# A change to a kernel

A Trainium2 kernel in Tile. Each change is traced through the code before it is run; then its result is given, and at the end why.

## The inputs

From the reference program:

~~~python
D_MODEL = 1024
BATCH = 1
SEQ = 1024
DEPTH = 2
CTX_LEN = 256
GRID_W = 64
NORM_EPS = 1e-6
D_MIX = D_MODEL
RG_WIDTH = D_MIX // 4
SSD_WIDTH = D_MIX // 4
DA_WIDTH = D_MIX - RG_WIDTH - SSD_WIDTH
RG_HEADS = 4
RG_BLOCK = RG_WIDTH // RG_HEADS
RG_CONV = 4
RG_C = 8.0
SSD_HEADDIM = 64
SSD_HEADS = SSD_WIDTH // SSD_HEADDIM
SSD_GROUPS = 2
SSD_STATE = 64
SSD_CONV = 4
SSD_CHUNK = 128
SSD_XBC = SSD_WIDTH + 2 * SSD_GROUPS * SSD_STATE
DA_HEADS = 4
DA_HEAD_DIM = DA_WIDTH // (2 * DA_HEADS)
DA_V_DIM = 2 * DA_HEAD_DIM
ROPE_BASE = 10000.0
Q_BLOCK = 128
D_FF = ((8 * D_MODEL + 3 * 256 - 1) // (3 * 256)) * 256
IN_SIZES = (RG_WIDTH, RG_WIDTH, SSD_WIDTH, SSD_XBC, 2 * SSD_HEADS, DA_WIDTH, DA_WIDTH, DA_HEADS * DA_V_DIM)
D_IN = sum(IN_SIZES)
IN_OFFSETS = tuple(int(v) for v in np.cumsum(IN_SIZES)[:-1])
kernel_name = "hybrid_rglru_ssd_diffattn_dit_block"
F32 = jnp.float32
~~~

The reference program's inputs, by name, type and shape:

~~~text
x: float32 [1, 1024, 1024]
c: float32 [1, 1024]
ctx: float32 [1, 256, 1024]
c_ctx: float32 [1024]
w_mod: float32 [2, 1024, 6144]
b_mod: float32 [2, 6144]
norm1_g: float32 [2, 1024]
w_in: float32 [2, 1024, 2824]
rg_conv_w: float32 [2, 4, 256]
rg_conv_b: float32 [2, 256]
rg_w_a: float32 [2, 2, 4, 64, 64]
rg_b_a: float32 [2, 2, 256]
rg_w_x: float32 [2, 2, 4, 64, 64]
rg_b_x: float32 [2, 2, 256]
rg_lambda: float32 [2, 2, 256]
ssd_conv_w: float32 [2, 4, 512]
ssd_conv_b: float32 [2, 512]
ssd_dt_bias: float32 [2, 2, 4]
ssd_a_log: float32 [2, 2, 4]
ssd_d: float32 [2, 4]
ssd_norm_g: float32 [2, 256]
da_lambda: float32 [2, 4, 64]
da_subln_g: float32 [2, 128]
w_out: float32 [2, 1024, 1024]
norm2_g: float32 [2, 1024]
w_gate: float32 [2, 1024, 2816]
w_up: float32 [2, 1024, 2816]
w_down: float32 [2, 2816, 1024]
final_norm_g: float32 [1024]
~~~

## The kernel

This version passes the check below. Parts that the changes do not touch are left out, as marked.

~~~python
import math
from contextlib import ExitStack
import concourse.bass as bass
import concourse.tile as tile
from concourse import mybir
from concourse._compat import with_exitstack
F32 = mybir.dt.float32
F32R = mybir.dt.float32r
AF = mybir.ActivationFunctionType
ALU = mybir.AluOpType
AX = mybir.AxisListType
P = 128
DM = 1024
KD = 8
NCX = 256
NLAT = 1024
T = NCX + NLAT
DEPTH = 2
DFF = 2816
NF = DFF // P
EPS = 1e-6
RAWB, SPLB, ADAB = 2, 3, 2
TAILQ = 2
BLK = {"c": (0, 256), "a": (256, 512), "b": (768, 512)}
C_RGX, C_RGG, C_Z, C_XBC, C_DT, C_Q, C_K, C_V = 0, 256, 512, 768, 1280, 1288, 1800, 2312
LN_EXP = "natural_log_exp_and_others"
GAP = 3
LAT0 = NCX + GAP
PADW = NCX + GAP + NLAT + GAP
CVW = NCX + GAP + NLAT
SEGS = ((0, 0, 256), (256, LAT0, 512), (768, LAT0 + 512, 512))
R_BMOD, R_N1, R_N2, R_RCW, R_RCB, R_RBA, R_RBX, R_RLAM = 0, 48, 56, 64, 72, 74, 78, 82
R_SCW, R_SCB, R_SNG, R_SUB, NROW = 86, 102, 106, 108, 109
@with_exitstack
def kernel_body(ctx: ExitStack, tc: tile.TileContext, I, out, dbg=None):
    nc = tc.nc
    sy = nc.sync
    dve = nc.vector
    act = nc.scalar
    pool = nc.gpsimd
    pe = nc.tensor
    const = ctx.enter_context(tc.tile_pool(name="const", bufs=1))
    wp = ctx.enter_context(tc.tile_pool(name="wp", bufs=1))
    tmp = ctx.enter_context(tc.tile_pool(name="tmp", bufs=6))
    uid = [0]
    def nm(s):
        uid[0] += 1
        return f"{s}{uid[0]}"
    def open_pool(name, bufs=1, space=None, side=None):
        kw = {} if space is None else {"space": space}
        if side is not None:
            kw["side"] = side
        return tc.alloc_tile_pool(name=nm(name), bufs=bufs, reuse_waits="tile", **kw)
    PS = [None]
    def open_banks(n):
        PS[0] = open_pool("ps", n, bass.MemoryType.PSUM)
    def close_banks():
        PS[0].release()
    def bank(shape):
        return PS[0].tile(shape, F32, tag="b", name=nm("b"))
    def t2k(shape, dt=F32):
        return tmp.tile(shape, dt, tag="t", name=nm("t"))
    def mm3(o, wh, wl, xh, xl, first, last):
        pe.matmul(o, wh, xh, start=first, stop=False)
        pe.matmul(o, wh, xl, start=False, stop=False)
        pe.matmul(o, wl, xh, start=False, stop=last)
    rr = {}
    def turn(key, seq):
        rr[key] = rr.get(key, -1) + 1
        return seq[rr[key] % len(seq)]
    def split(hi, lo, src, lo_eng=None):
        act.copy(hi, src)
        (lo_eng or dve).tensor_tensor(lo, src, hi.bitcast(F32), ALU.subtract)
    def weave(dep, fill):
        need = 0
        for more in dep:
            need += more
            while need > 0:
                got = next(fill, None)
                if got is None:
                    break
                need -= got
    def run(gen):
        for _ in gen:
            pass
    def chain(*gens):
        for g in gens:
            yield from g
    def alternate(*gens):
        gens = list(gens)
        while gens:
            for g in list(gens):
                got = next(g, None)
                if got is None:
                    gens.remove(g)
                else:
                    yield got
    class Weights:
        def __init__(self):
            self.specs, self.raw, self.out = [], {}, {}
            self.i = self.nd = self.ns = 0
        def add(self, parts, shape, eng=None, scale=None):
            self.specs.append((parts, shape, eng, scale))
        def dma(self):
            while self.nd < len(self.specs) and self.nd < self.ns + RAWB:
                parts, shape = self.specs[self.nd][:2]
                t = wp.tile(shape, F32, tag="raw", name=nm("wr"), bufs=RAWB)
                for dst, src in parts:
                    sy.dma_start(t if dst is None else t[dst], src)
                self.raw[self.nd] = t
                self.nd += 1
        def prepare(self, upto):
            while self.ns < min(upto, len(self.specs)):
                self.dma()
                _, shape, eng, scale = self.specs[self.ns]
                t = self.raw.pop(self.ns)
                hi = wp.tile(shape, F32R, tag="hi", name=nm("wh"), bufs=SPLB)
                lo = wp.tile(shape, F32R, tag="lo", name=nm("wl"), bufs=SPLB)
                if scale is None:
                    split(hi, lo, t, turn("w", (dve, dve, pool)) if eng is None else eng)
                else:
                    act.activation(hi, t, AF.Copy, scale=scale)
                    dve.scalar_tensor_tensor(lo, t, scale, hi.bitcast(F32), ALU.mult, ALU.subtract)
                self.out[self.ns] = (hi, lo)
                self.ns += 1
            self.dma()
        def get(self):
            self.prepare(self.i + 1)
            self.i += 1
            return self.out.pop(self.i - 1)
        def ahead(self, n=1):
            self.prepare(self.i + n)
    W = Weights()
    def cols(w, c0, n=P):
        return w[:, c0:c0 + n].rearrange("(k p) f -> p k f", p=P)
    def preload(name):
        return tc.keep_in_program_order(act.preload_act_table_set(name))
    open_banks(7)
    hf = open_pool("hf", side="right")
    h = hf.tile([P, KD, T], F32, name=nm("h"))
    st0 = open_pool("st0", side="right")
    stx = open_pool("stx")
    XT0 = {}
    def load_in(i):
        src = I["ctx"][0, i * P:(i + 1) * P, :] if i < 2 else I["x"][0, (i - 2) * P:(i - 1) * P, :]
        XT0[i] = stx.tile([P, DM], F32, name=nm("xt"))
        sy.dma_start(XT0[i], src)
    def tr_in(i):
        for q in range(2):
            ps = bank([P, 4, P])
            for j in range(4):
                pe.transpose(ps[:, j, :], XT0[i][:, (4 * q + j) * P:(4 * q + j + 1) * P], ident)
            (dve.tensor_copy if q else act.copy)(h[:, 4 * q:4 * q + 4, i * P:(i + 1) * P], ps)
    load_in(0)
    load_in(1)
    cr = const.tile([16, P], F32, name="cr")
    ident = const.tile([P, P], F32, name="ident")
# ... lines 158 to 160 left out
    cm = const.tile([P, 2, P], F32, name="cm")
# ... lines 162 to 164 left out
    M_LE, M_GE = cm[:, 0, :], cm[:, 1, :]
    gtr = const.tile([P, P], F32R, name="gtr")
    ltr = const.tile([P, P], F32R, name="ltr")
    ohr = const.tile([P, 2, P], F32R, name="ohr")
    oh = t2k([P, 2, P])
    ones = const.tile([P, P], F32, name="ones")
    epsc = const.tile([P, 1], F32, name="epsc")
# ... lines 172 to 193 left out
    cst = const.tile([P, KD, 32], F32, name="cst")
# ... lines 195 to 205 left out
    modT = [const.tile([P, 2, 48], F32, name=nm("mod")) for _ in range(DEPTH)]
    A1 = [const.tile([P, 2, 8], F32, name=nm("A1")) for _ in range(DEPTH)]
    A2 = [const.tile([P, 2, 8], F32, name=nm("A2")) for _ in range(DEPTH)]
    ADA = {"dma": 0, "i": 0}
    ADA_STEPS = [(l, g, half, k) for l in range(DEPTH) for g in range(3) for half in range(2) for k in range(KD)]
    def adaln_dma(upto, pl=None):
        while ADA["dma"] < min(upto, len(ADA_STEPS)):
            l, g, half, k = ADA_STEPS[ADA["dma"]]
            t = (pl or wp).tile([P, 4, 256], F32, tag="ada", name=nm("aw"), bufs=12 if pl else ADAB)
            src = I["w_mod"][l][k * P:(k + 1) * P, 2048 * g:2048 * (g + 1)].rearrange("p (j n) -> p j n", j=4)
            sy.dma_start(t, src[:, :, 256 * half:256 * half + 256])
            ADA["w", ADA["dma"]] = t
            ADA["dma"] += 1
    def adaln_step(upto, pl=None):
# ... lines 220 to 226 left out
        if k == 0:
            ADA[0] = PS[0].tile([P, 256], F32, tag="ada", name=nm("ada"), bufs=1)
        ps = ADA[0]
# ... lines 230 to 248 left out
    def sect(l, i, b, d):
        v = 1 if b == "c" else 0
        return modT[l][:, v, 8 * i + d:8 * i + d + 1]
    def dram(shape, name):
        return tc.dram_tile(shape, F32, name=nm(name))
    def norm_add(acc, h, b, d):
        s0, n = BLK[b]
        if d == 0:
            act.activation(acc, h[:, d, s0:s0 + n], AF.Square)
        else:
            sq = t2k([P, n])
            act.activation(sq, h[:, d, s0:s0 + n], AF.Square)
            dve.tensor_tensor(acc, acc, sq, ALU.add)
    def new_acc(b):
        return tmp.tile([P, BLK[b][1]], F32, tag="nacc", name=nm("nacc"), bufs=1)
    def norm(h, b, A, Sh, x, acc=None, pl=None):
        s0, n = BLK[b]
        ps = bank([P, n])
        if pl is None:
            pe.matmul(ps, ones, acc, start=True, stop=True)
            rstd = tmp.tile([P, n], F32, tag="nrs", name=nm("nrs"), bufs=1)
        else:
            for d in range(KD):
                sq = t2k([P, n])
                act.activation(sq, h[:, d, s0:s0 + n], AF.Square)
                pe.matmul(ps, ones, sq, start=(d == 0), stop=(d == KD - 1))
            rstd = pl.tile([P, n], F32, name=nm("nrs")) if b == "b" else tmp.tile([P, n], F32, tag={"c": "nacc", "a": "nrs"}[b], name=nm("nrs"), bufs=1)
            yield 0
        act.activation(rstd, ps, AF.Ln, scale=1.0 / DM, bias=epsc)
        act.activation(rstd, rstd, AF.Exp, scale=-0.5)
        yield 0
        if callable(x):
            x = x()
        for d in range(KD):
            t = t2k([P, n])
            if d % 2:
                dve.scalar_tensor_tensor(t, h[:, d, s0:s0 + n], A(d), rstd, ALU.mult, ALU.mult)
                act.activation(x[0][:, d, :], t, AF.Identity, bias=Sh(d))
                dve.scalar_tensor_tensor(x[1][:, d, :], t, Sh(d), x[0][:, d, :].bitcast(F32), ALU.add, ALU.subtract)
            else:
                pool.tensor_tensor(t, h[:, d, s0:s0 + n], rstd, ALU.mult)
                act.activation(x[0][:, d, :], t, AF.Identity, scale=A(d), bias=Sh(d))
                act.activation(t, t, AF.Identity, scale=A(d), bias=Sh(d))
                dve.tensor_tensor(x[1][:, d, :], t, x[0][:, d, :].bitcast(F32), ALU.subtract)
            yield 1.2
    def norm1(l, h, b, x, acc=None, pl=None):
        v = 1 if b == "c" else 0
        return norm(h, b, lambda d: A1[l][:, v, d:d + 1], lambda d: sect(l, 0, b, d), x, acc, pl)
    def norm2(l, h, b, x, acc=None):
        v = 1 if b == "c" else 0
        return norm(h, b, lambda d: A2[l][:, v, d:d + 1], lambda d: sect(l, 3, b, d), x, acc)
    def new_x(xp, b):
        n = BLK[b][1]
        return (xp.tile([P, KD, n], F32R, tag="xh" + b, name=nm("xh")),
                xp.tile([P, KD, n], F32R, tag="xl" + b, name=nm("xl")))
    def proj(w, X, b):
        n = BLK[b][1]
        ps = bank([P, n])
        for k in range(KD):
            mm3(ps, w[0][:, k, :], w[1][:, k, :], X[b][0][:, k, :], X[b][1][:, k, :], k == 0, k == KD - 1)
        W.ahead()
        return ps
    def ptime(b):
        return BLK[b][1] * 24 * 0.417e-3
    def unit(X, blks, evac, done=None, ada=0):
        w = W.get()
        for b in blks:
            evac(b, proj(w, X, b))
            adaln_step(ada)
            yield ptime(b)
        if done is not None:
            done()
    def silu2(dst, ps):
        t = t2k([P, ps.shape[-1]])
        act.activation(t, ps, AF.Tanh, scale=0.5)
        dve.scalar_tensor_tensor(dst, t, 1.0, ps, ALU.add, ALU.mult)
    for l in range(DEPTH):
        last = l == DEPTH - 1
        w_in = I["w_in"][l]
        def wcol(w, c0, eng=None, scale=None):
            W.add([(None, cols(w, c0))], [P, KD, P], eng, scale)
# ... lines 330 to 342 left out
        for hd in range(4):
            wcol(w_in, C_K + hd * P, dve)
            wcol(w_in, C_Q + hd * P, None, 0.125)
        for b in ("ab" if last else "cab"):
            for d in range(KD):
                wcol(I["w_out"][l], d * P)
        for fp in range(NF // 2):
# ... lines 350 to 352 left out
            for fi in range(2):
                f = 2 * fp + fi
                W.add([(None, I["w_down"][l][f * P:(f + 1) * P, :])], [P, DM])
    hD = dram([P, KD, T], "hD")
    prm_rows = [stx.tile([NROW, P], F32, name=nm("pr")) for _ in range(DEPTH)]
    rows = ((R_BMOD, "b_mod", "(r p) -> r p"), (R_N1, "norm1_g", "(r p) -> r p"), (R_N2, "norm2_g", "(r p) -> r p"),
# ... lines 359 to 363 left out
    def load_row(n):
        for _ in range(n):
            if small:
                l, r0, name, how = small.pop(0)
                src = I[name][l].rearrange(how, p=P)
                sy.dma_start(prm_rows[l][r0:r0 + src.shape[0], :], src)
# ... lines 370 to 377 left out
    def stats(b):
        s0, n = BLK[b]
        for i in range(s0 // P, (s0 + n) // P):
            tr_in(i)
        next(pend[b])
        next(pend[b])
    preload(LN_EXP)
    X = {}
    pend = {b: norm1(0, h, b, lambda b=b: X[b], None, st0) for b in "cab"}
    stats("c")
    for _ in range(4):
        adaln_step(16, stx)
    stats("a")
    for l in range(DEPTH):
        ps = bank([P, P])
        pe.transpose(ps[:, 0:NROW], prm_rows[l], ident[0:NROW, 0:NROW])
        t = const.tile([P, NROW], F32, name=nm("prm"))
# ... lines 395 to 403 left out
    stats("b")
    sy.dma_start(hD, h)
    stx.release()
    xp = open_pool("x")
    for b in "cab":
        X[b] = new_x(xp, b)
    run(pend["c"])
    run(pend["a"])
    for l in range(DEPTH):
        b8 = const.tile([P, 2, 8], F32, name=nm("b8"))
# ... lines 414 to 418 left out
        dk = const.tile([P, 2], F32, name=nm("dk"))
# ... lines 420 to 426 left out
        lw = const.tile([P, 4], F32, name=nm("lw"))
# ... lines 428 to 436 left out
    for l in range(DEPTH):
        t = prmT[l]
        d = {}
        half = const.tile([P, NROW], F32, name=nm("hf"))
        dve.tensor_scalar(half, t, 0.5, None, ALU.mult)
        d["half"] = half
        ca = const.tile([P, 2, 4], F32, name=nm("ca"))
# ... lines 444 to 450 left out
        gs = const.tile([P, 1], F32, name=nm("gs"))
        dve.tensor_scalar(gs, t[:, R_SUB:R_SUB + 1], 1.0 - lam_init, None, ALU.mult)
        d["gs"] = gs
        par.append(d)
    pend = pend["b"]
    for l in range(DEPTH):
        last = l == DEPTH - 1
        pt = prmT[l]
        half = par[l]["half"]
        ca = par[l]["ca"]
        ob = "ab" if last else "cab"
        mixD = [dram([P, T], "mix") for _ in range(8)]
        qD = [dram([P, T], "q") for _ in range(4)]
# ... lines 464 to 470 left out
        for n_, s_ in (("raw", [P, 10, 8]), ("dt", [P, 10, 8]), ("a", [P, 10, 8]), ("ah", [P, 10, 8]), ("al", [P, 10, 8]),
                       ("w", [P, 2, 10, 4]), ("dec", [P, 10, 4])):
            dtp[n_] = dtpool.tile(s_, F32, name=nm("dt" + n_))
        adhr = dtpool.tile([P, 10, 8], F32R, name=nm("adhr"))
        rgp = [open_pool("rg0"), None]
        def rgt(tag, bufs=1, w=CVW):
            return rgp[0 if tag in ("pad", "xc", "G") else 1].tile([P, w], F32, tag=tag, name=nm(tag), bufs=bufs)
        def conv_unit(wcol, bcol, cw, then, tag="cv"):
# ... lines 479 to 482 left out
            def evac(b, ps):
                s0, n = BLK[b]
                o = 2 + (s0 if b == "c" else s0 + GAP)
                act.copy(pad[:, o:o + n], ps)
            def done():
                cv = rgt(tag)
                act.activation(cv, pad[:, 0:CVW], AF.Identity, scale=cw[:, wcol(0):wcol(0) + 1], bias=cw[:, bcol:bcol + 1])
                for j in range(1, 4):
                    dve.scalar_tensor_tensor(cv, pad[:, j:j + CVW], cw[:, wcol(j):wcol(j) + 1], cv, ALU.mult, ALU.add)
                then(cv)
            return unit(X, "cab", evac, done)
        RGS = {}
        def rgx_unit(ch):
            return conv_unit(lambda j: R_RCW + 2 * j + ch, R_RCB + ch, pt, lambda cv: RGS.__setitem__(("x", ch), cv), "xc")
        def rgg_unit(ch):
            G = rgt("G")
            RGS["g", ch] = G
            def evac(b, ps):
                s0, n = BLK[b]
                o = s0 if b == "c" else s0 + GAP
                act.activation(G[:, o:o + n], ps, AF.Gelu_apprx_tanh)
            return unit(X, ob, evac)
        def xbc_unit(c4):
            def then(cv):
                t = rgt("ct")
                act.activation(t, cv, AF.Tanh)
                dve.scalar_tensor_tensor(t, t, 1.0, cv, ALU.add, ALU.mult)
                sy.dma_start(xbcD[:, c4, 0:NCX], t[:, 0:NCX])
                sy.dma_start(xbcD[:, c4, NCX:T], t[:, LAT0:CVW])
            return conv_unit(lambda j: R_SCW + 4 * j + c4, R_SCB + c4, half, then)
        def z_unit(c2):
            def evac(b, ps):
                s0, n = BLK[b]
                zt = t2k([P, n])
                silu2(zt, ps)
                sy.dma_start(zD[:, c2, s0:s0 + n], zt)
            return unit(X, ob, evac)
        def rglru(ch):
            xc = RGS["x", ch]
            G = RGS["g", ch]
            bd = {}
            for d in range(2):
                for wi, wn in enumerate(("rg_w_a", "rg_w_x")):
                    t = rgt(f"bd{d}{wi}", 1, P)
                    pool.memset(t, 0.0)
                    for hh in range(2):
                        sy.dma_start(t[64 * hh:64 * hh + 64, 64 * hh:64 * hh + 64], I[wn][l, d, 2 * ch + hh])
                    bd[d, wi] = t
            H = []
            yield 4
            for d in range(2):
                R, IX, A, Q = rgt("R"), rgt("I"), rgt("A"), rgt("Q")
                pool.memset(R[:, NCX:LAT0], 0.0)
                pool.memset(IX[:, NCX:LAT0], 0.0)
                for wi, dst, rb in ((0, R, R_RBA), (1, IX, R_RBX)):
                    for _, o, n in SEGS:
                        ps = bank([P, n])
                        pe.matmul(ps, bd[d, wi], xc[:, o:o + n], start=True, stop=True)
                        act.activation(dst[:, o:o + n], ps, AF.Tanh, scale=0.5, bias=half[:, rb + 2 * d + ch:rb + 2 * d + ch + 1])
                cc = 2 * d + ch
                yield 2.5
                act.activation(A, R, AF.Exp, scale=ca[:, 0, cc:cc + 1], bias=ca[:, 0, cc:cc + 1])
                act.activation(R, R, AF.Tanh, scale=ca[:, 1, cc:cc + 1], bias=ca[:, 1, cc:cc + 1])
                pool.tensor_tensor(Q, A, A, ALU.mult)
                yield 2.5
                dve.scalar_tensor_tensor(IX, IX, 1.0, xc, ALU.add, ALU.mult)
                yield 2.5
                dve.scalar_tensor_tensor(Q, Q, 1.0, R, ALU.add, ALU.mult)
                act.activation(Q, Q, AF.Sqrt)
                yield 2.5
                dve.scalar_tensor_tensor(IX, Q, 0.5, IX, ALU.mult, ALU.mult)
                hd = rgt("H") if d == 0 else R
                rev = (lambda a: a) if d == 0 else (lambda a: a[:, ::-1])
                dve.tensor_tensor_scan(rev(hd[:, 0:NCX]), rev(A[:, 0:NCX]), rev(IX[:, 0:NCX]), 0.0, ALU.mult, ALU.add)
                he = hd[:, NCX - 1:NCX] if d == 0 else hd[:, 0:1]
                yield 2.5
                dve.tensor_tensor_scan(rev(hd[:, LAT0:CVW]), rev(A[:, LAT0:CVW]), rev(IX[:, LAT0:CVW]), he, ALU.mult, ALU.add)
                H.append(hd)
                yield 2.5
            for s0, o, n in ((0, 0, NCX), (NCX, LAT0, NLAT)):
                if last and s0 == 0:
                    continue
                pool.tensor_tensor(H[0][:, o:o + n], H[0][:, o:o + n], H[1][:, o:o + n], ALU.add)
                pool.tensor_tensor(H[0][:, o:o + n], H[0][:, o:o + n], G[:, o:o + n], ALU.mult)
                sy.dma_start(mixD[ch][:, s0:s0 + n], H[0][:, o:o + n])
        def v_half(hv):
            w4 = [W.get(), W.get()]
            n = 256 if hv else 264
            for j in range(10):
                b = "c" if j < 2 else ("a" if j < 6 else "b")
                o = j * P - BLK[b][0]
                ps = bank([P, n])
                for k in range(KD):
                    mm3(ps, X[b][0][:, k, o:o + P], X[b][1][:, k, o:o + P],
                        w4[k // 4][0][:, k % 4, :], w4[k // 4][1][:, k % 4, :], k == 0, k == KD - 1)
                W.ahead()
                vt = t2k([P, 256])
                act.copy(vt, ps[:, 0:256])
                if hv == 0:
                    dve.tensor_copy(dtp["raw"][:, j, :], ps[:, 256:264])
                else:
                    adaln_step(ada0)
                sy.dma_start(vD[j * P:(j + 1) * P, 256 * hv:256 * hv + 256], vt)
                yield 2.65
        u = alternate(rgx_unit(0), rgg_unit(0))
        weave(pend, g_lim(u, 4))
        run(u)
        if l == 0:
            st0.release()
        hf.release()
        rgp[1] = open_pool("rg1")
        def lazy(*fs):
            for f in fs:
                yield from f()
        weave(rglru(0), f1 := lazy(*[(lambda c=c: xbc_unit(c)) for c in (2, 3, 0, 1)]))
        run(f1)
        run(rgx_unit(1))
        run(rgg_unit(1))
        weave(rglru(1), f2 := lazy(lambda: v_half(0), lambda: z_unit(0), lambda: z_unit(1)))
        run(f2)
        dtraw, dtv, adt, adh, adl, wdt, dec = (dtp[k] for k in ("raw", "dt", "a", "ah", "al", "w", "dec"))
        def ssd(sp):
            def st(shape, tag, bufs=1, dt=F32, p=sp):
                return p.tile(shape, dt, tag=tag, name=nm(tag), bufs=bufs)
            dve.tensor_tensor(dtraw, dtraw, bc8[l][:, 0:1, :].to_broadcast([P, 10, 8]), ALU.add)
            softplus(dtv.rearrange("p j c -> p (j c)"), dtraw.rearrange("p j c -> p (j c)"), [P, 80])
            dve.tensor_tensor(adt, dtv, bc8[l][:, 1:2, :].to_broadcast([P, 10, 8]), ALU.mult)
            act.copy(adhr, adt)
            act.copy(adh, adhr.bitcast(F32))
            dve.tensor_tensor(adl, adt, adh, ALU.subtract)
            yield 5
            pw = bank([P, 2, 10, 4])
            pe.matmul(pw[:, 0], gtr.bitcast(F32), adt[:, :, 0:4], start=True, stop=True)
            pe.matmul(pw[:, 1], ltr.bitcast(F32), adt[:, :, 4:8], start=True, stop=True)
            act.activation(wdt, pw, AF.Exp)
            for d in range(2):
                dve.tensor_tensor(wdt[:, d], wdt[:, d], dtv[:, :, 4 * d:4 * d + 4], ALU.mult)
            pd = bank([P, 10, 4])
            pe.matmul(pd, ohr.bitcast(F32)[:, 0, :], adt[:, :, 0:4], start=True, stop=False)
            pe.matmul(pd, ohr.bitcast(F32)[:, 1, :], adt[:, :, 4:8], start=False, stop=True)
            act.activation(dec, pd, AF.Exp)
            Hent = st([P, 10, 256], "He")
            pool.memset(Hent[0:64, 0, :], 0.0)
            pool.memset(Hent[64:128, 1, :], 0.0)
            XIN, XT, BWS, OTH = {}, {}, {}, {}
            def load_x(j):
                XIN[j] = st([P, 4, P], "xin", 4)
                sy.dma_start(XIN[j], xbcD[:, :, j * P:(j + 1) * P])
            def x_tok(j, n):
                ps = bank([P, n, P])
                for i in range(n):
                    pe.transpose(ps[:, i, :], XIN[j][:, i, :], ident)
                XT[j] = st([P, n, P], "xt", 3)
                act.copy(XT[j], ps)
            pa = open_pool("ssda")
            Sall = pa.tile([P, 10, 256], F32, name=nm("Sall"))
            load_x(0)
            load_x(1)
            for it in range(12):
                if it < 10:
                    if it + 2 < 10:
                        load_x(it + 2)
                    x_tok(it, 3)
                if 0 <= it - 2 < 10:
                    j = it - 2
                    ps = bank([P, 4, 64])
                    for hh in range(4):
                        pe.matmul(ps[:, hh, :], BWS[j][:, hh, :, :].rearrange("p d n -> p (d n)"),
                                  XT[j][:, hh // 2, 64 * (hh % 2):64 * (hh % 2) + 64], start=True, stop=True)
                    act.copy(Sall[:, j, :].rearrange("p (h q) -> p h q", h=4), ps)
                if 0 <= it - 1 < 10:
                    j = it - 1
                    BW = st([P, 4, 2, 64], "BW", 2, p=pa)
                    BWS[j] = BW
                    bv = XT[j][:, 2, :].rearrange("p (g n) -> p g n", g=2)
                    for d in range(2):
                        for g in range(2):
                            pool.tensor_tensor(BW[:, 2 * g:2 * g + 2, d, :],
                                               bv[:, g:g + 1, :].to_broadcast([P, 2, 64]),
                                               wdt[:, d, j, 2 * g:2 * g + 2][:, :, None].to_broadcast([P, 2, 64]), ALU.mult)
                yield 2.2
            orders = (list(range(10)), [1, 0] + list(range(9, 1, -1)))
            for s in range(9):
# ... lines 666 to 672 left out
                if s % 3 == 2:
                    yield 2.6
            pa.release()
            pb = open_pool("ssdb")
            cbd = []
            for i in range(2):
                t = pb.tile([P, 2, P], F32, name=nm("cbd"))
                pool.memset(t, 0.0)
                cbd.append(t)
            js = list(range(2 if last else 0, 10))
            nj = len(js)
            def b0(j):
                load_x(j)
                t0 = j * P
                Cd = st([P, 2, P], "Cd", 3, p=pb)
                csrc = xbcD[:, 3, t0:t0 + P].rearrange("(g n) t -> n g t", n=64)
                sy.dma_start(Cd[0:64], csrc)
                sy.dma_start(Cd[64:128], csrc)
                cb = cbd[j % 2]
                sy.dma_start(cb[0:64, 0, :], xbcD[0:64, 3, t0:t0 + P])
                sy.dma_start(cb[64:128, 1, :], xbcD[64:128, 3, t0:t0 + P])
                OTH["Cd", j] = Cd
            def b1(j):
                x_tok(j, 2)
                gp = bank([P, 2, P])
                pe.matmul(gp, XIN[j][:, 2, :], cbd[j % 2], start=True, stop=True)
                OTH["gp", j] = gp
                for d in range(2):
                    mk = (M_LE, M_GE)[d][:, None, :].to_broadcast([P, 4, P])
                    for n_, sc in (("amh", adh), ("aml", adl)):
                        t = st([P, 4, P], f"{n_}{d}", 1, F32R, p=pb)
                        pool.tensor_tensor(t, mk, sc[:, j, 4 * d:4 * d + 4][:, :, None].to_broadcast([P, 4, P]), ALU.mult)
                        OTH[n_, d, j] = t
            def b2(j):
                E = []
# ... lines 708 to 720 left out
                CE = st([P, 4, P], "CE", 1, p=pb)
# ... lines 722 to 733 left out
                    dve.tensor_tensor(E[0][:, 2 * g:2 * g + 2, :], E[0][:, 2 * g:2 * g + 2, :], gp[:, g:g + 1, :].to_broadcast([P, 2, P]), ALU.mult)
                OTH["M", j], OTH["CE", j] = E[0], CE
            def b3(j):
                t0 = j * P
                zt = st([P, 2, P], "z", 2, p=pb)
                sy.dma_start(zt, zD[:, :, t0:t0 + P])
                y = st([P, 2, P], "y", 2, p=pb)
                yp = bank([P, 2, 2, P])
                for g in range(2):
                    pe.matmul(yp[:, g], XT[j][:, g, :], OTH["M", j][:, 2 * g:2 * g + 2, :], start=True, stop=False)
                    pe.matmul(yp[:, g], Hent[:, j, P * g:P * g + P], OTH["CE", j][:, 2 * g:2 * g + 2, :], start=False, stop=True)
                for g in range(2):
                    for hh in range(2):
                        r = slice(64 * hh, 64 * hh + 64)
                        dve.scalar_tensor_tensor(y[r, g, :], XIN[j][r, g, :], dsk[l][r, g:g + 1], yp[r, g, hh, :], ALU.mult, ALU.add)
                dve.scalar_tensor_tensor(y, y, 0.5, zt, ALU.mult, ALU.mult)
                sq = st([P, 2, P], "sq", 1, p=pb)
                act.activation(sq, y, AF.Square)
                OTH["y", j], OTH["sq", j] = y, sq
            def b4(j):
                y = OTH["y", j]
                np_ = bank([P, 2, P])
                pe.matmul(np_, ones, OTH["sq", j], start=True, stop=True)
                rs = st([P, 2, P], "rs", 1, p=pb)
                act.activation(rs, np_, AF.Ln, scale=1.0 / P, bias=epsc)
                act.activation(rs, rs, AF.Exp, scale=-0.5)
                for g in range(2):
                    dve.scalar_tensor_tensor(y[:, g, :], y[:, g, :], pt[:, R_SNG + g:R_SNG + g + 1], rs[:, g, :], ALU.mult, ALU.mult)
                    sy.dma_start(mixD[2 + g][:, j * P:(j + 1) * P], y[:, g, :])
            b0(js[0])
            for it in range(nj + 3):
                if it + 1 < nj:
                    b0(js[it + 1])
                if 0 <= it - 3 < nj:
                    b4(js[it - 3])
                if 0 <= it - 2 < nj:
                    b3(js[it - 2])
                yield 2.6
                if 0 <= it - 1 < nj:
                    b2(js[it - 1])
                if it < nj:
                    b1(js[it])
                yield 2.6
            pb.release()
        def qk_unit(hd, isq):
            dst = (qD if isq else kD)[hd]
            def evac(b, ps):
                s0, n = BLK[b]
                y = t2k([P, n])
                if b == "c":
                    act.copy(y, ps)
                else:
                    o = s0 - NCX
                    rt = t2k([P, n])
                    dve.stream_shuffle(rt, ps, [i ^ 16 for i in range(32)])
                    dve.tensor_tensor(y, ps, cosT[:, o:o + n], ALU.mult)
                    pool.tensor_tensor(rt, rt, sinT[:, o:o + n], ALU.mult)
                    dve.tensor_tensor(y, y, rt, ALU.add)
                sy.dma_start(dst[:, s0:s0 + n], y)
            yield from unit(X, "ab" if (isq and last) else "cab", evac, None, ada0)
        rgp[1].release()
        rgp[0].release()
        rope = open_pool("rope")
        cosT = rope.tile([P, NLAT], F32, name=nm("cos"))
        sinT = rope.tile([P, NLAT], F32, name=nm("sin"))
        sy.dma_start(cosT, I["k_rope"][:, 0, :])
        sy.dma_start(sinT, I["k_rope"][:, 1, :])
        sp = open_pool("ssd")
        preload(LN_EXP)
        qk_units = [(lambda a=a, q=q: qk_unit(a, q)) for a in range(4) for q in (False, True)]
        f3 = lazy(lambda: v_half(1), *qk_units[:-TAILQ])
        weave(ssd(sp), f3)
        run(f3)
        sp.release()
        at0 = open_pool("att0", side="right")
        AT = {}
        def att(shape, tag, bufs=1, dt=F32, pl=None):
            return (pl or AT[1]).tile(shape, dt, tag=tag, name=nm(tag), bufs=bufs)
        AT[0] = at0
        HD = {}
        def prep(hd):
            q0 = NCX if last else 0
            eng = dve if hd == 0 else pool
            pl = AT[hd % 2]
            D = HD[hd] = {}
            def load(c, isq):
                t0 = q0 if isq else 0
                raw = D[c, isq] = att([P, T], "raw", 2, F32, at0)
                src = (qD if isq else kD)[hd][64 * c:64 * c + 64, t0:T]
                sy.dma_start(raw[0:64, t0:T], src)
                sy.dma_start(raw[64:128, t0:T], src)
            def first():
                for n in ("kh", "kl", "qs"):
                    D[n] = att([P, 2, T], n, 1, F32R, pl)
                load(0, False)
                load(1, False)
            def split_k(c):
                split(D["kh"][:, c, :], D["kl"][:, c, :], D[c, False], eng)
                load(c, True)
            def split_q(c):
                raw, qs = D[c, True][:, q0:T], D["qs"][:, c, q0:T]
                act.copy(qs, raw)
                eng.tensor_tensor(qs[64:128], raw[64:128], qs[64:128].bitcast(F32), ALU.subtract)
            def load_v():
                D["vt"] = att([P, 10, P], "v", 1, F32, pl)
                sy.dma_start(D["vt"], vD[:, hd * P:(hd + 1) * P].rearrange("(j p) d -> p j d", p=P))
            return [first, lambda: split_k(0), lambda: split_k(1), lambda: split_q(0), lambda: split_q(1), load_v]
        units = []
        for hd in range(4):
            units += [(hd, qb, qt) for qb in range(1, 5) for qt in range(2)]
            if not last:
                units.append((hd, 0, 1))
        per = len(units) // 4
        U = {}
        def nkey(qb):
            return NCX if qb == 0 else T
        def qk(i, c):
            hd, qb, qt = units[i]
            D = HD[hd]
            nk = nkey(qb)
            if c == 0:
                U[i] = dict(m=att([P, 4], "m", 3), l=att([P, 4], "l", 3), p=[])
            u = U[i]
            if qb == 0:
                if c == 1:
                    return
                parts = [(t, cc, t * P) for t in range(2) for cc in range(2)]
            else:
                parts = [(qt, c, qb * 256 + qt * P)]
            n = len(parts)
            s = sps.tile([P, n, nk], F32, tag="s", name=nm("s"))
            for a, (_, cc, tq) in enumerate(parts):
                for k0 in range(0, nk, 512):
                    w = min(512, nk - k0)
                    pe.matmul(s[:, a, k0:k0 + w], D["qs"][:, cc, tq:tq + P], D["kh"][:, cc, k0:k0 + w], start=True, stop=False)
                    pe.matmul(s[:, a, k0:k0 + w], D["qs"][:, cc, tq:tq + P], D["kl"][:, cc, k0:k0 + w], start=False, stop=True)
            dve.tensor_reduce(u["m"][:, c:c + n], s, AX.X, ALU.max, negate=True)
            pt_ = {cc: att([P, n // 2 * nk if n > 1 else nk], *(("p1", 3) if cc else ("p0", 4))) for cc in {cc for _, cc, _ in parts}}
            for a, (_, cc, _) in enumerate(parts):
                p = pt_[cc][:, a // 2 * nk:(a // 2 + 1) * nk]
                act.activation(p, s[:, a, :], AF.Exp, bias=u["m"][:, c + a:c + a + 1], accum_out=u["l"][:, c + a:c + a + 1])
                u["p"].append(p)
        def weigh(i):
            u = U[i]
            n = len(u["p"])
            dve.reciprocal(u["l"][:, 0:n], u["l"][:, 0:n])
            for a in range(1, n, 2):
                p = u["p"][a]
                pool.tensor_scalar(p, p, u["l"][:, a:a + 1], nlam[l], ALU.mult, ALU.mult)
        def combine(i):
            u = U[i]
            for a in range(0, len(u["p"]), 2):
                p0, p1 = u["p"][a:a + 2]
                dve.scalar_tensor_tensor(p0, p0, u["l"][:, a:a + 1], p1, ALU.mult, ALU.add)
# ... lines 888 to 901 left out
        def pv(i, part):
            hd, qb, _ = units[i]
            nch = nkey(qb) // P
            if part == 0:
                HD["o", hd, qb] = bank([P, 256])
            op = HD["o", hd, qb]
            for j in range(nch // 2 * part, nch // 2 * (part + 1)):
                pe.matmul(op, HD[hd]["vt"][:, j, :], HD["w", hd, qb][:, j, :], start=(j == 0), stop=(j == nch - 1))
            if part == 1:
                o = att([P, 256], "o", 3)
                dve.tensor_copy(o, op)
                HD["o", hd, qb] = o
# ... lines 914 to 920 left out
                return
            if part == 1:
                sp_ = bank([P, 256])
                pe.matmul(sp_, ones, HD["s", hd, qb], start=True, stop=True)
                rs = att([P, 256], "rs", 2)
                act.activation(rs, sp_, AF.Ln, scale=1.0 / P, bias=epsc)
                act.activation(rs, rs, AF.Exp, scale=-0.5)
                HD["r", hd, qb] = rs
                return
            rs = HD["r", hd, qb]
            dve.scalar_tensor_tensor(o, o, par[l]["gs"], rs, ALU.mult, ALU.mult)
            sy.dma_start(mixD[4 + hd][:, qb * 256:(qb + 1) * 256], o)
        todo = prep(0)
        todo.pop(0)()
        for _ in lazy(*qk_units[-TAILQ:]):
            if todo:
                todo.pop(0)()
        for f in todo:
            f()
        rope.release()
        dtpool.release()
        xp.release()
        close_banks()
        AT[1] = open_pool("att1")
        sps = open_pool("sps", 2, bass.MemoryType.PSUM)
        open_banks(2)
        preload(LN_EXP)
        todo = []
        nu = len(units)
        def isu(i):
            return 0 <= i < nu
        def second(i):
            return isu(i) and units[i][2] == 1
        for s in range(nu + 7):
            if s < nu and s % per == 0 and units[s][0] < 3:
                todo = prep(units[s][0] + 1)
            if isu(s - 3):
                trans(s - 3, 0)
            if isu(s - 1):
                weigh(s - 1)
            if second(s - 5):
                subln(s - 5, 0)
            if isu(s):
                qk(s, 0)
            if isu(s - 2):
                combine(s - 2)
            if isu(s - 3):
                trans(s - 3, 1)
            if second(s - 4):
                pv(s - 4, 0)
            if isu(s):
                qk(s, 1)
            if isu(s - 3):
                trans(s - 3, 2)
            if second(s - 4):
                pv(s - 4, 1)
            if second(s - 5):
                subln(s - 5, 1)
            if second(s - 6):
                subln(s - 6, 2)
            if todo:
                todo.pop(0)()
        AT[1].release()
        at0.release()
        close_banks()
        sps.release()
        open_banks(7)
        xp = open_pool("x")
        hf = open_pool("hf", side="right")
        h = hf.tile([P, KD, T], F32, name=nm("h"))
        ACC = {}
        def load_mix(b):
            s0, n = BLK[b]
            sy.dma_start(h[:, :, s0:s0 + n], hD[:, :, s0:s0 + n])
            mx = new_x(xp, b)
            for k in range(KD):
                mr = t2k([P, n])
                sy.dma_start(mr, mixD[k][:, s0:s0 + n])
                split(mx[0][:, k, :], mx[1][:, k, :], mr, (dve, pool)[k % 2])
            return {b: mx}
        def outproj(b, mx):
            s0, n = BLK[b]
            ACC[b] = None
            acc = None
            for d in range(KD):
                w = W.get()
                ps = proj(w, mx, b)
                yield ptime(b)
                dve.scalar_tensor_tensor(h[:, d, s0:s0 + n], ps, sect(l, 2, b, d), h[:, d, s0:s0 + n], ALU.mult, ALU.add)
                if acc is None:
                    acc = ACC[b] = new_acc(b)
                norm_add(acc, h, b, d)
        X2 = {}
        pend = None
        for b in ob:
            mx = load_mix(b)
            g = outproj(b, mx)
            if pend is not None:
                next(g)
                weave(pend, g)
            run(g)
            X2[b] = new_x(xp, b)
            pend = norm2(l, h, b, X2[b], ACC[b])
        hid = {}
        hp = open_pool("hid", side="right")
        def gate_up(fi, blks):
            wg, wu = W.get(), W.get()
            for b in blks:
                s0, n = BLK[b]
                g = proj(wg, X2, b)
                u = proj(wu, X2, b)
                s = t2k([P, n])
                silu2(s, g)
                dve.scalar_tensor_tensor(s, s, 0.5, u, ALU.mult, ALU.mult)
                hh = hp.tile([P, n], F32R, tag=f"hh{fi}{b}", name=nm("hh"))
                hl = hp.tile([P, n], F32R, tag=f"hl{fi}{b}", name=nm("hl"))
                split(hh, hl, s)
                hid[fi, b] = (hh, hl)
                if not last:
                    adaln_step(96)
                yield 2 * ptime(b)
        def down(b, wd, acc=False):
            s0, n = BLK[b]
            for d in range(KD):
                ps = bank([P, n])
                if d == 2:
                    W.ahead()
                for fi in range(2):
                    mm3(ps, wd[fi][0][:, d * P:(d + 1) * P], wd[fi][1][:, d * P:(d + 1) * P],
                        hid[fi, b][0], hid[fi, b][1], fi == 0, fi == 1)
                yield ptime(b) / 4
                dve.scalar_tensor_tensor(h[:, d, s0:s0 + n], ps, sect(l, 5, b, d), h[:, d, s0:s0 + n], ALU.mult, ALU.add)
                if acc:
                    if d == 0:
                        ACC[b] = new_acc(b)
                    norm_add(ACC[b], h, b, d)
        for fp in range(NF // 2):
            end = fp == NF // 2 - 1
            for fi in range(2):
                g = gate_up(fi, ob)
                if pend is not None:
                    early = [next(g) for _ in range(len(ob) - 1)] if False else None
                    weave(pend, g_lim(g, len(ob) - 1))
                    pend = None
                run(g)
            wd = [W.get(), W.get()]
            if not end:
                for b in ob:
                    run(down(b, wd))
            elif not last:
                X = {}
                for b in ob:
                    g = down(b, wd, True)
                    if pend is not None:
                        weave(pend, g)
                    run(g)
                    X[b] = new_x(xp, b)
                    if b == "c":
                        preload(LN_EXP)
                    pend = norm1(1, h, b, X[b], ACC[b])
            else:
                for b in ob:
                    run(down(b, wd))
        hp.release()
        if not last:
            hD = dram([P, KD, T], "hD")
            sy.dma_start(hD, h)
    gr = wp.tile([P, DM], F32, tag="raw", name=nm("gr"), bufs=RAWB)
    sy.dma_start(gr, I["final_norm_g"].partition_broadcast(P))
    for j in range(2, 10):
        ps2 = []
        ss = t2k([P, 4])
# ... lines 1093 to 1102 left out
        o = wp.tile([P, DM], F32, tag="hi" if j % 2 else "lo", name=nm("fo"), bufs=SPLB)
# ... lines 1104 to 1107 left out
    hf.release()
    xp.release()
    close_banks()
    in_order(tc, ("Pool",))
def in_order(tc, engines):
    info = mybir.DependencyInfo(mybir.DependencyClass.NoSync, mybir.DependencyReason.DATA)
    prev = {}
    for i in list(tc.nc.cur_bb.bb.instructions):
        e = str(i.engine).split(".")[-1]
        if e not in engines or "Tile" in type(i).__name__:
            continue
        if e in prev:
            tc.add_manual_dep(i, prev[e], info, reason="program order")
        prev[e] = i.name
def g_lim(g, n):
    for _ in range(n):
        got = next(g, None)
        if got is None:
            return
        yield got
_INS = ['x', 'c', 'ctx', 'c_ctx', 'w_mod', 'b_mod', 'norm1_g', 'w_in', 'rg_conv_w', 'rg_conv_b', 'rg_w_a', 'rg_b_a',
        'rg_w_x', 'rg_b_x', 'rg_lambda', 'ssd_conv_w', 'ssd_conv_b', 'ssd_dt_bias', 'ssd_a_log', 'ssd_d',
# ... lines 1130 to 1147 left out
def kernel(**inputs):
# ... lines 1149 to 1157 left out
    for name, a in given.items():
        arrays[f"in_{name}_dram"] = a
        aps[name] = nc.dram_tensor(f"in_{name}_dram", a.shape, _mybir.dt.from_np(a.dtype), kind="ExternalInput").ap()
    out = nc.dram_tensor("out_0_dram", (1, NLAT, DM), F32, kind="ExternalOutput").ap()
# ... lines 1162 to 1166 left out
~~~

## The check

Each version is built for the chip and then run in the instruction-level simulator with its race detector on. The run must end, and the outputs must be finite and agree with the reference within bounds. A version can fail by a data race, a semaphore race, a deadlock, NaN or inf, wrong values, a read of memory that it has not written, or a refusal by the build. The simulator fills memory that was never written with NaN and refuses most reads of bytes that still belong to an earlier tile. Tile gives a tile its slot at its first write; tiles of one tag take their slots in the order in which the code first writes them, while other ready work may be reordered; a deadlock over slots is found when the kernel is built.

## Change 1, to the kernel above

~~~diff
--- before.py
+++ after.py
@@ -21,6 +21,7 @@
 EPS = 1e-6
 RAWB, SPLB, ADAB = 2, 3, 2
 TAILQ = 2
+SHARE = (0.9, 0.9)
 BLK = {"c": (0, 256), "a": (256, 512), "b": (768, 512)}
 C_RGX, C_RGG, C_Z, C_XBC, C_DT, C_Q, C_K, C_V = 0, 256, 512, 768, 1280, 1288, 1800, 2312
 LN_EXP = "natural_log_exp_and_others"
@@ -71,10 +72,10 @@
     def split(hi, lo, src, lo_eng=None):
         act.copy(hi, src)
         (lo_eng or dve).tensor_tensor(lo, src, hi.bitcast(F32), ALU.subtract)
-    def weave(dep, fill):
+    def weave(dep, fill, share=1.0):
         need = 0
         for more in dep:
-            need += more
+            need += more * share
             while need > 0:
                 got = next(fill, None)
                 if got is None:
@@ -585,7 +586,8 @@
                 sy.dma_start(vD[j * P:(j + 1) * P, 256 * hv:256 * hv + 256], vt)
                 yield 2.65
         u = alternate(rgx_unit(0), rgg_unit(0))
-        weave(pend, g_lim(u, 4))
+        run(g_lim(u, 2 - last))
+        weave(pend, g_lim(u, 2))
         run(u)
         if l == 0:
             st0.release()
@@ -802,7 +804,7 @@
         preload(LN_EXP)
         qk_units = [(lambda a=a, q=q: qk_unit(a, q)) for a in range(4) for q in (False, True)]
         f3 = lazy(lambda: v_half(1), *qk_units[:-TAILQ])
-        weave(ssd(sp), f3)
+        weave(ssd(sp), f3, SHARE[l])
         run(f3)
         sp.release()
         at0 = open_pool("att0", side="right")
@@ -989,22 +991,24 @@
         hf = open_pool("hf", side="right")
         h = hf.tile([P, KD, T], F32, name=nm("h"))
         ACC = {}
+        MX = {}
         def load_mix(b):
             s0, n = BLK[b]
-            sy.dma_start(h[:, :, s0:s0 + n], hD[:, :, s0:s0 + n])
-            mx = new_x(xp, b)
+            mx = MX[b] = new_x(xp, b)
             for k in range(KD):
                 mr = t2k([P, n])
                 sy.dma_start(mr, mixD[k][:, s0:s0 + n])
                 split(mx[0][:, k, :], mx[1][:, k, :], mr, (dve, pool)[k % 2])
-            return {b: mx}
-        def outproj(b, mx):
+                if k == 0:
+                    sy.dma_start(h[:, :, s0:s0 + n], hD[:, :, s0:s0 + n])
+                yield 0
+        def outproj(b):
             s0, n = BLK[b]
             ACC[b] = None
             acc = None
             for d in range(KD):
                 w = W.get()
-                ps = proj(w, mx, b)
+                ps = proj(w, MX, b)
                 yield ptime(b)
                 dve.scalar_tensor_tensor(h[:, d, s0:s0 + n], ps, sect(l, 2, b, d), h[:, d, s0:s0 + n], ALU.mult, ALU.add)
                 if acc is None:
@@ -1012,13 +1016,16 @@
                 norm_add(acc, h, b, d)
         X2 = {}
         pend = None
-        for b in ob:
-            mx = load_mix(b)
-            g = outproj(b, mx)
+        run(load_mix(ob[0]))
+        for i, b in enumerate(ob):
+            side = [load_mix(ob[i + 1])] if i + 1 < len(ob) else []
             if pend is not None:
-                next(g)
-                weave(pend, g)
-            run(g)
+                side.insert(0, pend)
+            for _ in outproj(b):
+                for g in side:
+                    next(g, None)
+            for g in side:
+                run(g)
             X2[b] = new_x(xp, b)
             pend = norm2(l, h, b, X2[b], ACC[b])
         hid = {}
~~~

### Trace

1. The hunks in order.
 - a) It adds the constant `SHARE = (0.9, 0.9)`.
 - b) `weave` gains `share`, which scales `need`.
 - c) At the head of a layer, `run(g_lim(u, 2 - last))` precedes `weave(pend, g_lim(u, 2))`. This touches X, tags "t", "nacc", "nrs", and the PSUM tag "b".
 - d) `weave(ssd(sp), f3, SHARE[l])` changes how v and q/k units interleave with the ssd pieces.
 - e) `load_mix` becomes a generator. It stores into `MX[b]` and issues the h load after k = 0.
 - f) `outproj(b)` reads `MX`.
 - g) The block loop steps the pending norm2 and the next `load_mix` once per output tile d.

2. Hunks a and b. `SHARE` has two entries and l runs over 0 and 1. The default `share=1.0` leaves the other calls unchanged. `for more in dep` still runs the dependent generator to its end, whatever the fill gives, so no ssd or norm work can be dropped.

3. Hunk c, layer 0. `alternate(rgx_unit(0), rgg_unit(0))` gives the blocks x:c, g:c, x:a, g:a, x:b, g:b.
 - The first `run` takes x:c and g:c. They read `X["c"]`, which `run(pend["c"])` filled.
 - The weave may then take x:a and g:a. `run(pend["a"])` filled `X["a"]`.
 - Is `X["b"]` read before it is written? Its writer is `pend`, which has passed two yields in `stats("b")` and has eight d steps left. `g_lim(u, 2)` stops after g:a, and the weave ends only when `pend` is empty. The x:b unit comes in the later `run(u)`, so it reads a full tile.
 - rstd lies in `st0`, and `st0.release()` still follows `run(u)`.

4. Hunk c, layer 1. `last` is True, so `2 - last` is the integer 1, which `range` accepts. rgg runs over "ab", so u gives x:c, g:a, x:a, g:b, x:b.
 - The first `run` takes x:c only. The weave may take g:a and x:a, three in total, and g:b stays behind the weave.
 - `X["c"]` and `X["a"]` are complete. In the last down phase, norm1 for c is woven and exhausted while a runs, and norm1 for a while b runs.
 - The remaining `pend` for b has not started. Its first step reads `ACC["b"]` in tag "nacc", which has one buffer. Does the x:c unit take "nacc" or "nrs"? Its printed evacuation is `act.copy(pad[:, o:o + n], ps)`, and `proj` takes a bank and calls `W.ahead()`. Neither tag appears, so the accumulator survives. Parts of `conv_unit` and `adaln_step` are left out; the call here passes `ada` = 0.
 - h is still held, because `hf.release()` comes after `run(u)`.

5. The weight order under hunk c. `W.get()` runs on each unit's first step: x first, then g. Layer 1 now stops between the two, but the sequence of gets is the same as `specs`, with two units open at once out of `SPLB` = 3. No pairing of weights changes.

6. Hunk d. Does ssd need anything that the fill produces? It reads `dtp`, `xbcD` and `zD`. Those come from `v_half(0)`, the xbc units and the z units, all run before by `run(f1)` and `run(f2)`. The fill is `v_half(1)` and six q/k units, which write `vD`, `qD` and `kD`. These are read only in `prep`, after `run(f3)`. So a slower fill leaves nothing missing.

7. Do banks run short in the ssd phase? `gp` of b1(j) stays live over two yields until b2(j), and other banks are taken between. A yield of 2.6 now adds 2.34 to `need`. With `need` at most 0 beforehand, one fill piece of 2.56, 2.65 or 5.12 covers it. At share 1.0, 2.6 against a 2.56 piece could pull a second. The first yield of 5 adds 4.5, at most two pieces. Bank pressure is therefore not raised. Each projection bank of the fill is evacuated in its own piece by `act.copy(vt, ...)` or by `evac`, before the next yield.

8. Hunk e, the name and first write. `run(load_mix(ob[0]))` sets `MX[ob[0]]`, fills all eight k and loads h for that block. `outproj(ob[0])` then calls `proj(w, MX, b)`, which indexes `X[b][0]` and finds the pair. h is first touched by the DMA at k = 0. Its first compute access is the `scalar_tensor_tensor` of d = 0, emitted after the whole of that `load_mix`.

9. Hunk g, first block, layer 0, ob = "cab". side = [load_mix("a")]. `outproj` yields eight times, and after each yield one step of `load_mix` runs, k = 0 to 7. The first step allocates `MX["a"]` and loads h columns 256 to 767, while outproj works on columns 0 to 255. `for g in side: run(g)` then finishes the generator. Then `X2["c"] = new_x(xp, "c")` takes tags xhc and xlc, with one buffer each. Can it wait for ever on `MX["c"]`? The last reader of `MX["c"]` is proj d = 7, already emitted, and X2 is first written later, in norm2.

10. Hunk g, middle block a. side = [norm2 c, load_mix("b")]. is unchanged; the question is the single "nacc" buffer: is the new accumulator written before the old one is read, which could close a slot cycle?
 - outproj a, d = 0: `ps = proj(...)`, then `yield ptime(b)`.
 - The side step follows. norm2 c emits `pe.matmul(ps, ones, acc, ...)`, which reads the old accumulator, then Ln and Exp into "nrs".
 - outproj then resumes, and `acc = ACC[b] = new_acc(b)` makes the next tile.
 The read is emitted before the new tile's first write, so that wait is satisfiable. The old form got the same order by `next(g)`.

11. Counts for norm2 c: one step for rstd, then eight for d. Eight side calls give rstd and d = 0 to 6, and `run(g)` gives d = 7. Only then is the norm2 for a created, and its "nrs" write comes in block b. So "nrs" with one buffer is also free in code order. X2["c"] is complete before gate_up.

12. Last block b: side = [norm2 a]. `load_mix("b")` was completed during block a, so `MX["b"]` and its h columns are written. norm2 b remains as `pend` and goes to `weave(pend, g_lim(g, len(ob) - 1))`, as before. For layer 1, ob = "ab" gives load_mix a, then b. Context columns of `mixD` and h are neither loaded nor read there.

13. Tag "t", six buffers, now carries `mr`, the norm's `t` and norm_add's `sq` interleaved. `mr` is consumed by the two instructions of `split` before `load_mix` yields. The norm's `t` is consumed before its own yield, and `sq` by the add at once. At every yield no such tile has a pending reader, so each slot wait points to earlier code. `in_order` fixes Pool in that same code order, which agrees with the slot order.

14. DMA order. On `sy`, the h load now follows the first `mr` load. The Trainium skill's DMA page says that two DMAs on one queue are not ordered in completion. Here they write different tiles, and each consumer has its own dependency through Tile. The `hD` and `mixD` sources are DRAM tiles written earlier in code, which Tile tracks. The engines and operands of every moved instruction are unchanged: fp32 SBUF and PSUM operands on DVE, SBUF only on Pool. No tile size or pool lifetime grows.

15. Python names: `i` and `g` are rebound in `kernel_body`. The closures that use `i` (`load_in`, `qk`, `weigh`, `pv` among them) take it as a parameter. `norm2` binds `b` as an argument, so the later loop values do not reach it.

16. Weighing. No step found a read before its writer, a changed weight pairing, or a slot wait that points forward. The riskiest new access is the one-buffer "nacc" handover in outproj with the norm stepped from `side`. It is closed by `yield ptime(b)` standing before `new_acc(b)`, and by `side.insert(0, pend)` having the pending norm's first step read the old tile at that yield. The forecast is that the version builds, runs to the end and matches the reference.

Verdict before the run: it passes the check (chance of passing: 92 in 100).

### Result

The version passed the check.

## Why change 1 passed

A near version read memory that it had not written, or went out of bounds:

~~~text
RuntimeError: Attempt to read data for sbuf tensor xh2453_14479 (id: 1550) accessed memory that's potentially conflicting with
  - xh1469_7537 (line 303, id: 978)
~~~

From that version to this one:

~~~diff
--- before.py
+++ after.py
@@ -587,5 +587,5 @@
                 yield 2.65
         u = alternate(rgx_unit(0), rgg_unit(0))
-        run(g_lim(u, 2))
+        run(g_lim(u, 2 - last))
         weave(pend, g_lim(u, 2))
         run(u)
~~~

The place that could most easily break is layer 1's reading of `X["b"]`. There `rgg_unit` runs over "ab", so `alternate` gives x:c, g:a, x:a, g:b, x:b: only three pieces come before the first that reads `X["b"]`, against four in layer 0.

`X["b"]` is filled by `pend`, one d slice per step, inside `weave`. With `2 - last` the first `run` takes x:c and `g_lim(u, 2)` allows g:a and x:a, so g:b is traced after `weave` has exhausted `pend`.

The near line `run(g_lim(u, 2))` takes x:c and g:a, which leaves x:a and g:b for the weave. `pend` yields 1.2 per slice and x:a costs 5.12, so `need` is 0.88 after the fifth slice and pulls g:b. Its `proj` reads k = 0 to 7 while slices 5 to 7 are unwritten.

The message reports a read through `xh2453` of bytes conflicting with the earlier `xh1469`. It names no block; likely the new and an older high half in block b's slot. The code decides piece order and counts; the refusal rule comes from the check and the message. Layer 0 has four pieces before x:b, so 2 + 2 is safe there.

On a chip. No chip run of this version is shown, and a pass in the simulator leaves that open.

The trace in hindsight. The forecast was right. Steps 3 and 4 decided it: step 3 closes layer 0, and step 4 counts "three in total" and keeps g:b behind the weave in layer 1. Step 16 ranks the "nacc" handover as riskiest, while the near run shows how narrow the layer 1 piece count is; step 4 had closed that one. The pass settles the "nacc", "nrs" and slot-order doubts of steps 10, 11 and 13 for the simulator. Step 4 names the left-out parts of `conv_unit` and `adaln_step`; step 5's pairing of gets with `specs` also touches left-out lines.

To carry over. When pieces of a consumer are pulled ahead of or between the steps of its producer, count the pieces before the first reader of the unfinished tile separately for every layer or block list, since a last layer that skips a block shortens the count.
